# A change to a kernel

A Trainium2 kernel in raw Bass. Each change is traced through the code before it is run; then its result is given, and at the end why.

## The inputs

From the reference program:

~~~python
D_MODEL = 1024
BATCH = 1
SEQ = 1024
DEPTH = 1
HEAD_DIM = 64
N_Q_HEADS = D_MODEL // HEAD_DIM
N_KV_HEADS = 2
GQA_GROUP = N_Q_HEADS // N_KV_HEADS
WINDOW = 128
ATTN_WIDTH = N_Q_HEADS * HEAD_DIM
KV_WIDTH = N_KV_HEADS * HEAD_DIM
N_BUCKETS = 32
MAX_DISTANCE = 128
SGU_WIDTH = D_MODEL
SGU_GROUPS = 8
SGU_GROUP_DIM = SGU_WIDTH // SGU_GROUPS
CHUNK = 128
N_BRANCHES = 2
EPS = 1e-6
NEG_INF = -1e30
SPLITS = (ATTN_WIDTH, KV_WIDTH, KV_WIDTH, ATTN_WIDTH, SGU_WIDTH, SGU_WIDTH, SGU_WIDTH, D_MODEL, D_MODEL)
IN_COLS = 2 * ATTN_WIDTH + 2 * KV_WIDTH + 3 * SGU_WIDTH + N_BRANCHES * D_MODEL
kernel_name = "hybrid_swa_sink_gmlp_gated_block"
_drawn_inputs = setup_inputs
def setup_inputs(seed: int = 0) -> dict:
    key = jax.random.key(seed)
    ks = jax.random.split(key, 16)
    f32 = jnp.float32
    nrm = lambda k, shape, s: jax.random.normal(k, shape, f32) * s
    return {
        "x": nrm(ks[0], (BATCH, SEQ, D_MODEL), 1.0),
        "rel_bias": nrm(ks[1], (N_BUCKETS, N_Q_HEADS), 0.5),
        "pre_norm": 1.0 + nrm(ks[2], (DEPTH, D_MODEL), 0.05),
        "post_norm": 1.0 + nrm(ks[3], (DEPTH, D_MODEL), 0.05),
        "w_in": nrm(ks[4], (DEPTH, D_MODEL, IN_COLS), D_MODEL ** -0.5),
        "sinks": nrm(ks[5], (DEPTH, N_Q_HEADS), 0.5),
        "sgu_ln_g": 1.0 + nrm(ks[6], (DEPTH, SGU_WIDTH), 0.05),
        "sgu_ln_b": nrm(ks[7], (DEPTH, SGU_WIDTH), 0.02),
        "w_spatial": nrm(ks[8], (DEPTH, SGU_GROUPS, CHUNK, CHUNK), CHUNK ** -0.5),
        "b_spatial": 1.0 + nrm(ks[9], (DEPTH, SGU_GROUPS, CHUNK), 0.1),
        "w_branch_a": nrm(ks[10], (DEPTH, ATTN_WIDTH, D_MODEL), ATTN_WIDTH ** -0.5),
        "w_branch_b": nrm(ks[11], (DEPTH, SGU_WIDTH, D_MODEL), SGU_WIDTH ** -0.5),
        "w_out": nrm(ks[12], (DEPTH, D_MODEL, D_MODEL), D_MODEL ** -0.5),
    }
def setup_inputs(seed=0):
    import zlib
    import numpy as np
    out = dict(_drawn_inputs(seed))
    spreads = {}
    factors = {'sinks': 8.0, 'sgu_ln_g': 2.929, 'sgu_ln_b': 7.314}
    for name, (base, spread) in spreads.items():
        noise = np.random.default_rng([zlib.crc32(name.encode()), seed]).standard_normal(out[name].shape)
        drawn = base * np.exp(spread * noise) if base else spread * noise
        out[name] = __import__('jax').numpy.asarray(drawn.astype(out[name].dtype))
    for name, factor in factors.items():
        out[name] = (out[name] * factor).astype(out[name].dtype)
    return out
~~~

## The kernel

This version passes the check below. Parts that the changes do not touch are left out, as marked.

~~~python
import numpy as np
import concourse.bass as bass
from concourse import mybir
from contextlib import ExitStack
P = 128
D_MODEL = 1024
SEQ = 1024
HEAD_DIM = 64
N_HEADS = D_MODEL // HEAD_DIM
N_KV = 2
KT = D_MODEL // P
NT = SEQ // P
HALF = 512
N_BUCKETS = 32
MAX_DISTANCE = 128
WINDOW = 128
EPS = 1e-6
NEG_INF = -1e30
PAIRS = N_HEADS // 2
PAIRS_PER_KV = PAIRS // N_KV
Q_COL = 0
K_COL = Q_COL + D_MODEL
V_COL = K_COL + N_KV * HEAD_DIM
GA_COL = V_COL + N_KV * HEAD_DIM
U_COL = GA_COL + D_MODEL
VB_COL = U_COL + D_MODEL
GB_COL = VB_COL + D_MODEL
MGA_COL = GB_COL + D_MODEL
MGB_COL = MGA_COL + D_MODEL
N_U = NT
N_MB = N_U + 2 * KT
N_KVU = N_MB + 2 * KT
N_ATT = N_KVU + 2
N_YA = N_ATT + 3 * PAIRS
N_OUT = N_YA + KT
BIAS_ROW = 3 * P
WARM_UP = 24
def bucket_runs():
    dist = np.arange(WINDOW)
    exact = N_BUCKETS // 2
    large = exact + (np.log(np.maximum(dist, exact) / exact)
                     / np.log(MAX_DISTANCE / exact) * (N_BUCKETS - exact)).astype(np.int32)
    bucket = np.where(dist < exact, dist, np.minimum(large, N_BUCKETS - 1))
    return [(int(b), int(np.argmax(bucket == b)), int(np.sum(bucket <= b))) for b in np.unique(bucket)]
class Chain:
    def __init__(self, eng, sem):
        self.eng, self.sem, self.base, self.k = eng, sem, 0, 0
    def link(self, ins):
        self.k += 1
        ins.then_inc(self.sem, 1)
        self.eng.wait_ge(self.sem, self.base + self.k)
    def at(self, base):
        self.base, self.k = base, 0
def build(nc, x, rel_bias, pre_norm, post_norm, w_in, sinks, sgu_ln_g, sgu_ln_b,
# ... lines 55 to 58 left out
    ACT = mybir.ActivationFunctionType
    ALU = mybir.AluOpType
# ... lines 61 to 64 left out
    mix_d = nc.dram_tensor("mix_d", [KT, P, SEQ], f32)
    acc_d = nc.dram_tensor("acc_d", [KT, P, SEQ], f32)
    sig_d = nc.dram_tensor("sig_d", [KT, P, SEQ], f32)
    bias_d = nc.dram_tensor("bias_d", [N_HEADS, BIAS_ROW], f32)
    skew_d = nc.dram_tensor("skew_d", [N_HEADS, P, BIAS_ROW], f32)
    with ExitStack() as ctx:
        def sb(name, shape, dt=f32, scope=ctx):
            return scope.enter_context(nc.sbuf_tensor(name, shape, dt))
        def sem(name):
            return ctx.enter_context(nc.semaphore(name))
# ... lines 75 to 85 left out
        ident = sb("ident", [P, P])
# ... lines 87 to 106 left out
        with ExitStack() as s0:
# ... lines 108 to 111 left out
            bs_b = sb("bs_b", [P, KT * P], f32, s0)
            mix_b = [sb(f"mix_b{b}", [P, KT * P], f32, s0) for b in range(2)]
            vn_hi = sb("vn_hi", [P, D_MODEL], f32r, s0)
            vn_lo = sb("vn_lo", [P, D_MODEL], f32r, s0)
            ws_hi = sb("ws_hi", [P, KT * P], f32r, s0)
            ws_lo = sb("ws_lo", [P, KT * P], f32r, s0)
        with ExitStack() as s1:
            k_hi = sb("k_hi", [P, N_KV * SEQ], f32r, s1)
            k_lo = sb("k_lo", [P, N_KV * SEQ], f32r, s1)
# ... lines 121 to 131 left out
        acc = [ctx.enter_context(nc.psum_tensor(f"acc{b}", [P, 1024], f32)) for b in range(2)]
        ps_t = ctx.enter_context(nc.psum_tensor("ps_t", [P, 1024], f32))
        ps_m = ctx.enter_context(nc.psum_tensor("ps_m", [P, 1024], f32))
# ... lines 135 to 137 left out
        unit_done = sem("unit_done")
        acc_free = [sem(f"acc_free{b}") for b in range(2)]
        x_in = [sem(f"x_in{b}") for b in range(2)]
        pre_in, ln_in, bs_in, wsp_in = sem("pre_in"), sem("ln_in"), sem("bs_in"), sem("wsp_in")
# ... lines 142 to 147 left out
        ht_in = [sem(f"ht_in{b}") for b in range(2)]
        vb_in = [sem(f"vb_in{b}") for b in range(4)]
        vb_lo_dve, vb_lo_pool = sem("vb_lo_dve"), sem("vb_lo_pool")
        wsh_ok, wsl_ok = sem("wsh_ok"), sem("wsl_ok")
        vg_ok, var_ok, lnr_ok, vn_ok = sem("vg_ok"), sem("var_ok"), sem("lnr_ok"), sem("vn_ok")
        vnh_ok, vnl_ok = sem("vnh_ok"), sem("vnl_ok")
        mix_done, mix_ok = sem("mix_done"), sem("mix_ok")
        mix_out = [sem(f"mix_out{b}") for b in range(2)]
        mix_in, gelu_ok, gate_t_ok, um_ok, prod_ok = sem("mix_in"), sem("gelu_ok"), sem("gate_t_ok"), sem("um_ok"), sem("prod_ok")
        ghi_ok, g_ready = sem("ghi_ok"), sem("g_ready")
# ... lines 158 to 177 left out
        def stand_alone(eng):
            eng.sem_inc(waited, 1)
        def tile(buf, i, n=SEQ):
            return buf[:, bass.ds(i * n, n)]
        def col3(buf, i):
            return buf[:, :].rearrange("p (k s) -> p k s", k=KT)[:, :, bass.ds(i * P, P)]
        def k3(buf):
            return buf[:, :].rearrange("p (k s) -> p k s", k=KT)
        land = (raw[0], raw[1], buf_t, buf_a)
        vb_by_pool = (2, 4, 6)
        vb_by_dve = tuple(k for k in range(KT) if k not in vb_by_pool)
        def wo_land(s):
            return raw[s % 2] if s < 6 else x_r[s % 2]
        def wait_wo(eng, s):
            if s in (5, 7):
                eng.wait_ge(wo_lo_dve, 1 if s == 5 else 2)
            else:
                eng.wait_ge(lo_done, N_OUT + (s if s < 5 else 5) + 1)
        def wait_vb_lo(eng, k):
            if k in vb_by_pool:
                eng.wait_ge(vb_lo_pool, vb_by_pool.index(k) + 1)
            else:
                eng.wait_ge(vb_lo_dve, vb_by_dve.index(k) + 1)
        def half(c, i=0, s=0):
            return c // 2 + (s // 2) * i if s else c // 2
        @block.sync
        def _(sp):
            def load_raw(n, b, src, col):
                sp.wait_ge(hi_done, n - 1)
                stand_alone(sp)
                sp.wait_ge(lo_done, n - 1)
                stand_alone(sp)
                sp.dma_start(raw[b][:, :].rearrange("p (k c) -> p k c", c=P),
                             src[:, :, bass.ds(col, P)]).then_inc(raw_in[b], 16)
            def load_x(t, b):
                sp.dma_start(x_b[b][:, :], x[0, bass.ds(t * P, P), :]).then_inc(x_in[b], 16)
            def load_vb(k):
                if k >= 4:
                    wait_vb_lo(sp, k - 4)
                sp.dma_start(land[k % 4][:, :], w_in_t[:, k, VB_COL:VB_COL + D_MODEL]).then_inc(vb_in[k % 4], 16)
            def copy_h(t, b):
                sp.wait_ge(hs_lo, t + 1)
                stand_alone(sp)
                for src, dst in ((w_hi[b], ht_hi), (w_lo[b], ht_lo)):
                    sp.dma_start(col3(dst, t).bitcast(f32), k3(src).bitcast(f32)).then_inc(ht_in[b], 16)
            load_x(0, 0)
            sp.dma_start(pre_b[:, :], pre_norm[0:1, :].to_broadcast([P, D_MODEL])).then_inc(pre_in, 16)
# ... lines 225 to 234 left out
            sp.dma_start(lnb_b[:, :], sgu_ln_b[0:1, :].to_broadcast([P, D_MODEL])).then_inc(ln_in, 16)
            sp.dma_start(bs_b[:, :], b_spatial.rearrange("a g t -> a (g t)").to_broadcast([P, KT * P])).then_inc(bs_in, 16)
            sp.dma_start(sink_b[:, :], sinks[0:1, :].to_broadcast([P, N_HEADS])).then_inc(sink_in, 16)
            sp.dma_start(rel_t[:, :], rel_bias.rearrange("b h -> h b"), allow_slow_non_contiguous=True).then_inc(rel_in, 16)
            def spill_mix(t, b):
                sp.wait_ge(mix_ok, t + 1)
                stand_alone(sp)
                sp.dma_start(mix_d[:, :, bass.ds(t * P, P)].rearrange("g p s -> p g s"),
                             mix_b[b][:, :].rearrange("p (g s) -> p g s", g=KT)).then_inc(mix_out[b], 16)
            def next_x(t, b):
                sp.wait_ge(tr_done, t)
                load_x(t, b)
                copy_h(t - 2, b)
# ... lines 248 to 264 left out
            def load_mix(g):
                sp.dma_start(buf_b[:, :], mix_d[bass.ds(g, 1), :, :].rearrange("a p s -> p (a s)")).then_inc(mix_in, 16)
            for b in range(2):
                sp.wait_ge(mix_out[b], 16 * (1 + NT // 2))
            load_mix(0)
            sp.wait_ge(bias_made, 1)
# ... lines 271 to 288 left out
            def load_pair(p, i, r, last):
                    n = N_ATT + 3 * r + 6 * i
                    load_raw(n + 1, 1 - r, w_in_t, GA_COL + p * P)
                    load_raw(n + 2, r, w_in_t, MGA_COL + p * P)
                    sp.wait_ge(scores_used, 8 * p + 1)
                    sp.dma_start(bias_t[:, :].rearrange("p (h j) -> p h j", h=2),
                                 bass.AP(skew_d, p * (2 * P * BIAS_ROW) + (P - 1),
                                         [[BIAS_ROW - 1, P], [P * BIAS_ROW, 2], [1, 2 * P]])).then_inc(bias_in, 16)
                    if not last:
                        load_raw(n + 3, 1 - r, w_in_t, Q_COL + (p + 1) * P)
# ... lines 299 to 306 left out
            def load_wo(s, signal):
                hf, kk = s // 4, s % 4
                sp.dma_start(wo_land(s)[:, :].rearrange("p (k c) -> p k c", k=2),
                             w_out_t[:, 2 * kk:2 * kk + 2, hf * HALF:(hf + 1) * HALF]).then_inc(signal, 16)
# ... lines 311 to 324 left out
            def load_res(t, b):
                sp.dma_start(x_r[b][:, :], x[0, bass.ds(t * P, P), :]).then_inc(xr_in[b], 16)
            def store(t, b):
                sp.wait_ge(y_ok, t + 1)
                sp.dma_start(out[0, bass.ds(t * P, P), :], (buf_a, buf_b)[b][:, :]).then_inc(y_out[b], 16)
            def store_last():
                for hf in range(2):
                    sp.wait_ge(y_ok, NT + hf)
                    cols = slice(hf * HALF, (hf + 1) * HALF)
                    sp.dma_start(out[0, SEQ - P:SEQ, cols], buf_b[:, cols]).then_inc(y_out[1], 16)
# ... lines 335 to 346 left out
        def _(pe):
            def products(b, lh, ll, rh, rl):
                ops = []
                for k in range(KT):
                    for l, r, kind in ((lh, rh, 0), (lh, rl, 1), (ll, rh, 2)):
                        for hf in range(2):
                            ops.append((acc[b][:, hf * HALF:(hf + 1) * HALF], l[:, k * P:(k + 1) * P],
                                        r[:, k * SEQ + hf * HALF:k * SEQ + (hf + 1) * HALF],
                                        k == 0 and kind == 0, k == KT - 1 and kind == 2))
                return ops
            def run(ops):
                last = None
                for o, l, r, a, z in ops:
                    last = nc.tensor.matmul(o, l, r, start=a, stop=z, skip_group_check=True)
                return last
            def start_unit(n, hn, b):
                pe.wait_ge(lo_done, n + 1)
                pe.wait_ge(acc_free[b], hn)
            def unit(n, hn, b, rh, rl):
                start_unit(n, hn, b)
                run(products(b, w_hi[b], w_lo[b], rh, rl)).then_inc(unit_done, 1)
            def transpose_h(t, b):
                pe.wait_ge(h_ok, t + 1)
                for k in range(KT):
                    last = nc.tensor.transpose(ps_t[:, k * P:(k + 1) * P], x_b[b][:, k * P:(k + 1) * P], ident[:, :])
                last.then_inc(tr_done, 1)
            def mix(t):
                pe.wait_ge(vnl_ok, t + 1)
                if not (isinstance(t, int) and t == 0):
                    pe.wait_ge(mix_ok, t)
                for g in range(KT):
                    c = slice(g * P, (g + 1) * P)
                    nc.tensor.matmul(ps_m[:, c], vn_hi[:, c], ws_hi[:, c], start=True, stop=False, skip_group_check=True)
                    nc.tensor.matmul(ps_m[:, c], vn_hi[:, c], ws_lo[:, c], start=False, stop=False, skip_group_check=True)
                    last = nc.tensor.matmul(ps_m[:, c], vn_lo[:, c], ws_hi[:, c], start=False, stop=True, skip_group_check=True)
                last.then_inc(mix_done, 1)
            def vb_unit(t, b, mixes=True, more=True):
                pe.wait_ge(hs_lo, t + 1)
                ops = products(b, w_hi[b], w_lo[b], g_hi, g_lo)
                run(ops[:12])
                if mixes:
                    mix(t - 2)
                run(ops[12:22])
                if more:
                    transpose_h(t + 1, 1 - b)
                run(ops[22:]).then_inc(unit_done, 1)
            def unit_with_mix(n, b, t):
                start_unit(n, half(n), b)
                ops = products(b, w_hi[b], w_lo[b], ht_hi, ht_lo)
                run(ops[:12])
                mix(t)
                run(ops[12:]).then_inc(unit_done, 1)
            pe.wait_ge(const_ok, 1)
            for _ in range(WARM_UP):
                nc.tensor.transpose(ps_m[:, 0:P], ident[:, :], ident[:, :])
            transpose_h(0, 0)
            pe.wait_ge(hs_lo, 1)
            ops = products(0, w_hi[0], w_lo[0], g_hi, g_lo)
            for k in range(KT):
                wait_vb_lo(pe, k)
# ... lines 407 to 409 left out
                if k == 5:
# ... lines 411 to 414 left out
                    last_w.then_inc(tr_done, 1)
            last.then_inc(unit_done, 1)
            vb_unit(1, 1, mixes=False)
            pe.wait_ge(wsl_ok, 1)
            vb_unit(2, 0)
            with pe.Fori(1, NT // 2 - 1) as i:
# ... lines 421 to 423 left out
            for b in range(2):
                pe.wait_ge(ht_in[b], 16 * NT)
            unit_with_mix(N_U, 0, NT - 2)
            unit_with_mix(N_U + 1, 1, NT - 1)
# ... lines 428 to 447 left out
                def scores(blk):
                    s = 8 * p + blk
                    if blk == 0:
                        pe.wait_ge(acc_free[r], q_rows)
                    pe.wait_ge(scores_used, s + 1)
                    lo = P if blk == 0 else 0
                    kc = kv * SEQ + (blk - 1) * P
                    for h in range(2):
                        for kbuf, a in ((k_hi, True), (k_lo, False)):
                            last = nc.tensor.matmul(ps_s[:, h * 256 + lo:(h + 1) * 256], q_st[h][:, blk * P:(blk + 1) * P],
                                                    kbuf[:, kc + lo:kc + 256], start=a, stop=not a, skip_group_check=True)
                    last.then_inc(scores_ok, 1)
                def transpose_p(blk):
                    s = 8 * p + blk
                    pe.wait_ge(prob_ok, s + 1)
                    if blk > 0:
                        pe.wait_ge(ptl_ok, s)
                    for h in range(2):
                        for kb in ((1,) if blk == 0 else (0, 1)):
                            c0 = (2 * h + kb) * P
                            last = nc.tensor.transpose(ps_p[:, c0:c0 + P], prob[blk % 3][:, c0:c0 + P], ident[:, :])
                    last.then_inc(pt_done, 1)
# ... lines 470 to 486 left out
                def start_ya(j):
                    start_unit(N_YA + j, half(N_YA), j)
                    if j == 0:
                        pe.wait_ge(g_ready, 2 * KT - 1)
# ... lines 491 to 530 left out
            def out_half(t, b, hf, ks=range(KT), first=False):
                rh, rl = ((wo_hi, wo_lo) if hf == 0 else (g_hi[:, 0:KT * HALF], g_hi[:, KT * HALF:2 * KT * HALF]))
                for k in ks:
                    if first and k % 2 == 0:
                        wait_wo(pe, 4 * hf + k // 2)
                    for l, r, kind in ((w_hi[b], rh, 0), (w_hi[b], rl, 1), (w_lo[b], rh, 2)):
                        last = nc.tensor.matmul(acc[b][:, hf * HALF:(hf + 1) * HALF], l[:, k * P:(k + 1) * P],
                                                r[:, k * HALF:(k + 1) * HALF], start=(k == 0 and kind == 0),
                                                stop=(k == KT - 1 and kind == 2), skip_group_check=True)
                return last
            def out_start(n_copies, ht, b):
                pe.wait_ge(mt_hi, n_copies)
                pe.wait_ge(mt_lo, n_copies)
                pe.wait_ge(acc_free[b], half(N_OUT, ht, 2))
# ... lines 545 to 554 left out
            with pe.Fori(1, NT // 2 - 1) as i:
                for b in range(2):
                    out_start(2 * i + b + 3, i, b)
                    out_half(2 * i + b, b, 0)
                    out_half(2 * i + b, b, 1).then_inc(unit_done, 1)
            for b in range(2):
                t = NT - 2 + b
                out_start(t + 3, NT // 2 - 1, b)
                last = out_half(t, b, 0)
                if b:
                    last.then_inc(half_done, 1)
                out_half(t, b, 1).then_inc(unit_done, 1)
        @block.scalar
        def _(act):
            def split_hi(n, hn, b, dst=None):
                act.wait_ge(raw_in[b], 16 * (hn + 1 - N_U // 2))
                act.wait_ge(unit_done, n - 1)
                nc.scalar.activation(w_hi[b][:, :] if dst is None else dst, raw[b][:, :], ACT.Copy).then_inc(hi_done, 1)
            def vb_hi(k):
                act.wait_ge(vb_in[k % 4], 16 * (k // 4 + 1))
                nc.scalar.activation(tile(g_hi, k), land[k % 4][:, :], ACT.Copy).then_inc(hi_done, 1)
            def square_x(t, ht, b):
                act.wait_ge(x_in[b], 16 * (ht + 1))
                nc.scalar.activation(junk[:, :], x_b[b][:, :], ACT.Square, accum_out=ssq[:, b:b + 1]).then_inc(ssq_ok, 1)
            def h_hi(t, n_tr, b):
                act.wait_ge(tr_done, n_tr)
                nc.scalar.activation(w_hi[b][:, :], ps_t[:, :], ACT.Copy).then_inc(hs_hi, 1)
            def gelu_v(t, b):
                act.wait_ge(unit_done, t + 1)
                nc.scalar.activation(buf_a[:, :], acc[b][:, :], ACT.Gelu).then_inc(acc_free[b], 1)
            def vn_split(t):
                act.wait_ge(vn_ok, t + 1)
                nc.scalar.activation(vn_hi[:, :], buf_a[:, :], ACT.Copy).then_inc(vnh_ok, 1)
            for b in range(2):
                act.sem_inc(mix_out[b], 16)
            act.sem_inc(spill_out, 16)
            act.sem_inc(lo_done, N_U)
            square_x(0, 0, 0)
            vb_hi(0)
            vb_hi(1)
            h_hi(0, 1, 0)
            vb_hi(2)
            square_x(1, 0, 1)
            for k in range(3, KT):
                vb_hi(k)
            h_hi(1, 2, 1)
            act.wait_ge(tr_done, 3)
            nc.scalar.activation(ws_hi[:, :], ps_m[:, :], ACT.Copy).then_inc(wsh_ok, 1)
            wait_vb_lo(act, KT - 1)
            gelu_v(0, 0)
            with act.Fori(0, NT // 2 - 1) as i:
                for b in (1, 0):
                    t = 2 * i + 2 - b
                    square_x(t + 1, i + 1, 1 - b)
                    act.wait_ge(ht_in[1 - b], 32 * (i + 1))
                    h_hi(t + 1, t + 3, 1 - b)
                    vn_split(t - 1)
                    act.wait_ge(vnl_ok, t)
                    gelu_v(t, b)
            act.wait_ge(mix_done, NT - 2)
            vn_split(NT - 2)
            act.wait_ge(ht_in[0], 16 * NT)
            split_hi(N_U, half(N_U), 0)
            act.wait_ge(vnl_ok, NT - 1)
            gelu_v(NT - 1, 1)
            act.wait_ge(ht_in[1], 16 * NT)
            split_hi(N_U + 1, half(N_U + 1), 1)
            act.wait_ge(mix_done, NT - 1)
            vn_split(NT - 1)
            act.wait_ge(vnl_ok, NT)
            with act.Fori(0, KT) as g:
                n = N_U + 2 * g
                act.wait_ge(unit_done, n + 1)
                nc.scalar.activation(buf_a[:, :], acc[0][:, :], ACT.Gelu).then_inc(acc_free[0], 1)
                split_hi(n + 2, half(N_U + 2, g, 2), 0)
                act.wait_ge(unit_done, n + 2)
                act.wait_ge(um_ok, g + 1)
                nc.scalar.activation(buf_t[:, :], acc[1][:, :], ACT.Tanh, scale=0.5).then_inc(gate_t_ok, 1)
                split_hi(n + 3, half(N_U + 3, g, 2), 1)
                act.wait_ge(prod_ok, g + 1)
                nc.scalar.activation(tile(g_hi, g), buf_t[:, :], ACT.Copy).then_inc(ghi_ok, 1)
            act.wait_ge(g_ready, KT)
            with act.Fori(0, KT) as j:
                n = N_MB + 2 * j
                act.wait_ge(unit_done, n + 1)
                act.wait_ge(acc_free[1], half(N_MB, j, 2))
                nc.scalar.activation(buf_t[:, :], acc[0][:, :], ACT.Tanh, scale=0.5).then_inc(acc_free[0], 1)
# ... lines 642 to 644 left out
                act.dma_start(acc_d[bass.ds(j, 1), :, :].rearrange("a p s -> p (a s)"), buf_a[:, :]).then_inc(spill_out, 16)
            act.wait_ge(unit_done, N_KVU + 1)
            act.wait_ge(spill_out, 16 * (1 + KT))
            nc.scalar.activation(buf_a[:, :], acc[0][:, :], ACT.Copy).then_inc(acc_free[0], 1)
            split_hi(N_ATT, half(N_ATT), 0)
            act.wait_ge(acc_free[0], half(N_KVU) + 1)
# ... lines 651 to 659 left out
            def q_split(p, n0, hn, r):
                act.wait_ge(unit_done, n0 + 1)
                nc.scalar.activation(q_st[0][0:64, :], acc[r][0:64, :], ACT.Copy).then_inc(q_hi_ok, 1)
                nc.scalar.activation(q_st[1][64:128, :], acc[r][64:128, :], ACT.Copy).then_inc(q_hi_ok, 1)
                split_hi(n0 + 2, hn, r)
# ... lines 665 to 724 left out
            def load_merge(j):
                act.dma_start(buf_t[:, :], sig_d[bass.ds(j, 1), :, :].rearrange("a p s -> p (a s)")).then_inc(sigr_in, 16)
                act.dma_start(buf_a[:, :], acc_d[bass.ds(j, 1), :, :].rearrange("a p s -> p (a s)")).then_inc(accr_in, 16)
            def merged_hi(j):
                act.wait_ge(mrg_ok, j + 1)
                nc.scalar.activation(tile(ht_hi, j), buf_b[:, :], ACT.Copy).then_inc(mhi_ok, 1)
# ... lines 731 to 740 left out
            def split_out(s):
                r = N_OUT + s
                if s < 6:
                    act.wait_ge(raw_in[r % 2], 16 * (r // 2 + 1 - N_U // 2))
                else:
                    act.wait_ge(wo_in[s - 6], 16)
                if s >= 4:
                    act.wait_ge(unit_done, N_OUT)
                nc.scalar.activation(tile(wo_hi if s < 4 else g_hi, s % 4), wo_land(s)[:, :], ACT.Copy).then_inc(hi_done, 1)
            def tile_hi(t, b, k0=0, k1=KT):
                act.wait_ge(unit_done, N_OUT + t - 1)
                nc.scalar.activation(w_hi[b][:, k0 * P:k1 * P].rearrange("p (k s) -> p k s", k=k1 - k0),
                                     ht_hi[:, :].bitcast(f32).rearrange("p (k s) -> p k s", k=KT)[:, k0:k1, bass.ds(t * P, P)],
                                     ACT.Copy).then_inc(mt_hi, 1)
# ... lines 755 to 765 left out
            def square_out(t, b, cols=slice(0, D_MODEL), acc_to=None):
                nc.scalar.activation(junk[:, cols], acc[b][:, cols], ACT.Square,
                                     accum_out=ssq[:, b:b + 1] if acc_to is None else acc_to).then_inc(osq_ok, 1)
# ... lines 769 to 773 left out
            with act.Fori(0, NT // 2 - 1) as i:
                for b in range(2):
                    t = 2 * i + b
                    act.wait_ge(mt_hi, t + 4)
                    act.wait_ge(unit_done, N_OUT + t + 1)
                    square_out(t, b)
                    tile_hi(t + 2, b)
            act.wait_ge(osq_ok, NT - 2)
            act.wait_ge(unit_done, N_OUT + NT - 1)
            square_out(NT - 2, 0)
            for hf in range(2):
# ... lines 785 to 787 left out
                else:
                    act.wait_ge(unit_done, N_OUT + NT)
                square_out(NT - 1, 1, slice(hf * HALF, (hf + 1) * HALF), ssq_h[:, hf:hf + 1])
        @block.gpsimd
        def _(pool):
            def split_lo(n, b):
                pool.wait_ge(hi_done, n + 1)
                nc.gpsimd.tensor_tensor(w_lo[b][:, :], raw[b][:, :], w_hi[b][:, :].bitcast(f32), ALU.subtract).then_inc(lo_done, 1)
            def split_lo_to(n, src, dst, hi):
                pool.wait_ge(hi_done, n + 1)
                nc.gpsimd.tensor_tensor(dst, src[:, :], hi.bitcast(f32), ALU.subtract).then_inc(lo_done, 1)
            def rsqrt_h(t, b):
                pool.wait_ge(msq_ok, t + 1)
                nc.gpsimd.tensor_tensor(rstd[:, b:b + 1], msq[:, b:b + 1], neg_half[:, :], ALU.pow).then_inc(rstd_ok, 1)
            def rsqrt_ln(t):
                pool.wait_ge(var_ok, t + 1)
                nc.gpsimd.tensor_tensor(ln_rstd[:, :], var_eps[:, :], neg_half[:, :], ALU.pow).then_inc(lnr_ok, 1)
            def vn_low(t):
                pool.wait_ge(vnh_ok, t + 1)
                nc.gpsimd.tensor_tensor(vn_lo[:, :], buf_a[:, :], vn_hi[:, :].bitcast(f32), ALU.subtract).then_inc(vnl_ok, 1)
            nc.gpsimd.memset(neg_half[:, :], -0.5).then_inc(pool_own, 1)
            nc.gpsimd.memset(ident[:, :], 0.0).then_inc(pool_own, 1)
            pool.wait_ge(pool_own, 2)
            nc.gpsimd.affine_select(out=ident[:, :], in_=ident[:, :], compare_op=ALU.not_equal, fill=1.0, base=0,
                                    pattern=[[-1, P]], channel_multiplier=1).then_inc(const_ok, 1)
            rsqrt_h(0, 0)
            def vb_lo(k):
                pool.wait_ge(hi_done, k + 1)
                nc.gpsimd.tensor_tensor(tile(g_lo, k), land[k % 4][:, :], tile(g_hi, k).bitcast(f32), ALU.subtract).then_inc(vb_lo_pool, 1)
            rsqrt_h(1, 1)
            vb_lo(vb_by_pool[0])
            vb_lo(vb_by_pool[1])
            pool.wait_ge(wsp_in, 16)
            nc.gpsimd.affine_select(out=buf_b[:, :].rearrange("p (g s) -> p g s", g=KT),
                                    in_=buf_b[:, :].rearrange("p (g s) -> p g s", g=KT), compare_op=ALU.is_ge, fill=0.0,
                                    base=0, pattern=[[0, KT], [-1, P]], channel_multiplier=1).then_inc(wsp_ok, 1)
            vb_lo(vb_by_pool[2])
            with pool.Fori(0, NT // 2 - 1) as i:
                for b in (1, 0):
                    t = 2 * i + 2 - b
                    rsqrt_h(t + 1, 1 - b)
                    rsqrt_ln(t - 1)
                    vn_low(t - 1)
            rsqrt_ln(NT - 2)
            vn_low(NT - 2)
            split_lo(N_U, 0)
            rsqrt_ln(NT - 1)
            split_lo(N_U + 1, 1)
            vn_low(NT - 1)
            pool.wait_ge(rel_in, 16)
            nc.gpsimd.memset(bias_row[:, :], NEG_INF / HEAD_DIM ** -0.5).then_inc(pool_own, 1)
            pool.wait_ge(pool_own, 3)
            for bucket, d0, d1 in bucket_runs():
                last = nc.gpsimd.tensor_scalar(bias_row[:, 2 * P - d1:2 * P - d0],
# ... lines 842 to 849 left out
            split_lo(N_ATT + 2, 0)
            def pair(p, i, c, r, final=False):
                n0 = c + 6 * i
                for k in range(8):
                    s = 8 * p + k
                    lo = P if k == 0 else 0
                    pool.wait_ge(inv_ok, s + 1)
                    stand_alone(pool)
                    for h in range(2):
# ... lines 859 to 882 left out
            def split_out(s):
                r = N_OUT + s
                if s < 4:
                    split_lo_to(r, wo_land(s), tile(wo_lo, s), tile(wo_hi, s))
                else:
                    split_lo_to(r, wo_land(s), tile(g_hi, s), tile(g_hi, s - 4))
            for s in range(4):
                split_out(s)
            def rsqrt_out(t, b):
                pool.wait_ge(oms_ok, t + 1)
                nc.gpsimd.tensor_tensor(rstd[:, b:b + 1], msq[:, b:b + 1], neg_half[:, :], ALU.pow).then_inc(ors_ok, 1)
            for s in (4, 6):
                split_out(s)
# ... lines 896 to 899 left out
        def _(dve):
            own = Chain(dve, dve_own)
            def mean_sq(t, b):
                dve.wait_ge(ssq_ok, t + 1)
                nc.vector.tensor_scalar(msq[:, b:b + 1], ssq[:, b:b + 1], 1.0 / D_MODEL, EPS, ALU.mult, ALU.add).then_inc(msq_ok, 1)
            def norm_h(t, b):
                dve.wait_ge(rstd_ok, t + 1)
                nc.vector.scalar_tensor_tensor(out=x_b[b][:, :], in0=x_b[b][:, :], scalar=rstd[:, b:b + 1],
                                               in1=pre_b[:, :], op0=ALU.mult, op1=ALU.mult).then_inc(h_ok, 1)
            def h_lo(t, b):
                dve.wait_ge(hs_hi, t + 1)
                nc.vector.tensor_tensor(w_lo[b][:, :], ps_t[:, :], w_hi[b][:, :].bitcast(f32), ALU.subtract).then_inc(hs_lo, 1)
            def mix_read(t, ht, b):
                dve.wait_ge(mix_done, t + 1)
                dve.wait_ge(mix_out[b], 16 * (ht + 1))
                nc.vector.tensor_tensor(mix_b[b][:, :], ps_m[:, :], bs_b[:, :], ALU.add).then_inc(mix_ok, 1)
            def layer_norm(t, ht, b):
                dve.wait_ge(acc_free[b], ht + 1)
                for hf in range(2):
                    last = nc.vector.bn_stats(bn6[:, 6 * hf:6 * hf + 6], buf_a[:, hf * HALF:(hf + 1) * HALF])
                own.link(last)
                stand_alone(dve)
                own.link(nc.vector.bn_aggr(mean_var[:, :], bn6[:, :].rearrange("p (a s) -> p a s", s=6)))
                nc.vector.tensor_scalar(var_eps[:, :], mean_var[:, 1:2], EPS, None, ALU.add).then_inc(var_ok, 1)
                dve.wait_ge(lnr_ok, t + 1)
                own.link(nc.vector.tensor_scalar(buf_a[:, :], buf_a[:, :], mean_var[:, 0:1], ln_rstd[:, 0:1],
                                                 ALU.subtract, ALU.mult))
                own.link(nc.vector.tensor_tensor(buf_a[:, :], buf_a[:, :], lng_b[:, :], ALU.mult))
                nc.vector.tensor_tensor(buf_a[:, :], buf_a[:, :], lnb_b[:, :], ALU.add).then_inc(vn_ok, 1)
            LN_LINKS = 4
            def vb_lo(k):
                dve.wait_ge(hi_done, k + 1)
                nc.vector.tensor_tensor(tile(g_lo, k), land[k % 4][:, :], tile(g_hi, k).bitcast(f32), ALU.subtract).then_inc(vb_lo_dve, 1)
            def step(t, ht, b, mixes=True):
                mean_sq(t + 1, 1 - b)
                norm_h(t + 1, 1 - b)
                layer_norm(t - 1, ht, 1 - b)
                if mixes:
                    mix_read(t - 2, ht - b, b)
                h_lo(t + 1, 1 - b)
            mean_sq(0, 0)
            dve.wait_ge(pre_in, 16)
            norm_h(0, 0)
            vb_lo(0)
            vb_lo(1)
            h_lo(0, 0)
            mean_sq(1, 1)
            norm_h(1, 1)
            vb_lo(3)
            vb_lo(5)
            vb_lo(7)
            h_lo(1, 1)
            dve.wait_ge(wsh_ok, 1)
            nc.vector.tensor_tensor(ws_lo[:, :], ps_m[:, :], ws_hi[:, :].bitcast(f32), ALU.subtract).then_inc(wsl_ok, 1)
            dve.wait_ge(ln_in, 32)
            dve.wait_ge(bs_in, 16)
            step(1, 0, 1, mixes=False)
            step(2, 0, 0)
            with dve.Fori(1, NT // 2 - 1) as i:
                own.at(2 * LN_LINKS * i)
                for b in (1, 0):
                    step(2 * i + 2 - b, i, b)
            own.at(LN_LINKS * (NT - 2))
            layer_norm(NT - 2, NT // 2 - 1, 0)
            mix_read(NT - 3, NT // 2 - 2, 1)
            layer_norm(NT - 1, NT // 2 - 1, 1)
            mix_read(NT - 2, NT // 2 - 1, 0)
            mix_read(NT - 1, NT // 2 - 1, 1)
            with dve.Fori(0, KT) as g:
                dve.wait_ge(acc_free[0], half(N_U + 2, g, 2))
                dve.wait_ge(mix_in, 16 * (g + 1))
                nc.vector.tensor_tensor(buf_a[:, :], buf_a[:, :], buf_b[:, :], ALU.mult).then_inc(um_ok, 1)
                dve.wait_ge(gate_t_ok, g + 1)
                nc.vector.scalar_tensor_tensor(out=buf_t[:, :], in0=buf_t[:, :], scalar=1.0, in1=acc[1][:, :],
                                               op0=ALU.add, op1=ALU.mult).then_inc(acc_free[1], 1)
                dve.wait_ge(um_ok, g + 1)
                dve.wait_ge(acc_free[1], half(N_U + 2, g, 2))
# ... lines 977 to 979 left out
                dve.wait_ge(ghi_ok, g + 1)
                nc.vector.tensor_tensor(tile(g_lo, g), buf_t[:, :], tile(g_hi, g).bitcast(f32), ALU.subtract).then_inc(g_ready, 1)
            base = own.base + own.k
            with dve.Fori(0, KT) as j:
                own.at(base + j)
                dve.wait_ge(acc_free[0], half(N_MB + 2, j, 2))
                own.link(nc.vector.tensor_scalar(buf_t[:, :], buf_t[:, :], 0.5, 0.5, ALU.mult, ALU.add))
                dve.wait_ge(unit_done, N_MB + 2 + 2 * j)
                dve.wait_ge(spill_out, 16 * (j + 1))
                nc.vector.tensor_tensor(buf_a[:, :], acc[1][:, :], buf_t[:, :], ALU.mult).then_inc(acc_free[1], 1)
# ... lines 990 to 1007 left out
            def q_lo(p, r):
                dve.wait_ge(q_hi_ok, 2 * p + 1)
                nc.vector.tensor_tensor(q_st[0][64:128, :], acc[r][0:64, :], q_st[0][0:64, :].bitcast(f32), ALU.subtract)
                dve.wait_ge(q_hi_ok, 2 * p + 2)
                nc.vector.tensor_tensor(q_st[1][0:64, :], acc[r][64:128, :], q_st[1][64:128, :].bitcast(f32),
                                        ALU.subtract).then_inc(acc_free[r], 1)
# ... lines 1014 to 1076 left out
            def tile_lo(t, b, k0=0, k1=KT):
                dve.wait_ge(unit_done, N_OUT + t - 1)
                nc.vector.tensor_copy(w_lo[b][:, k0 * P:k1 * P].rearrange("p (k s) -> p k s", k=k1 - k0),
                                      ht_lo[:, :].bitcast(f32).rearrange("p (k s) -> p k s", k=KT)[:, k0:k1, bass.ds(t * P, P)]
                                      ).then_inc(mt_lo, 1)
            def merge(j, i, b):
                    dve.wait_ge(unit_done, N_YA + 1 + b + 2 * i)
                    dve.wait_ge(sigr_in, 16 * (j + 1))
                    nc.vector.tensor_tensor(buf_b[:, :], acc[b][:, :], buf_t[:, :], ALU.mult).then_inc(acc_free[b], 1)
                    dve.wait_ge(acc_free[b], half(N_YA + 2, i, 2))
                    dve.wait_ge(accr_in, 16 * (j + 1))
                    nc.vector.tensor_tensor(buf_b[:, :], buf_b[:, :], buf_a[:, :], ALU.add).then_inc(mrg_ok, 1)
                    dve.wait_ge(mhi_ok, j + 1)
                    nc.vector.tensor_tensor(tile(ht_lo, j), buf_b[:, :], tile(ht_hi, j).bitcast(f32), ALU.subtract).then_inc(g_ready, 1)
# ... lines 1091 to 1107 left out
            def weigh(b, cols=slice(0, D_MODEL)):
                return nc.vector.tensor_tensor(ys[b][:, cols], acc[b][:, cols], buf_t[:, cols], ALU.mult).then_inc(yw_ok, 1)
            def mean_sq_out(b):
                nc.vector.tensor_scalar(msq[:, b:b + 1], ssq[:, b:b + 1], 1.0 / D_MODEL, EPS, ALU.mult, ALU.add).then_inc(oms_ok, 1)
            def norm_out(b, cols=slice(0, D_MODEL)):
                nc.vector.scalar_tensor_tensor(out=ys[b][:, cols], in0=ys[b][:, cols], scalar=rstd[:, b:b + 1],
                                               in1=x_r[b][:, cols], op0=ALU.mult, op1=ALU.add).then_inc(y_ok, 1)
            def out_tile(t, b, ht, first):
                if not first:
                    dve.wait_ge(y_out[b], 16 * ht)
                dve.wait_ge(osq_ok, t + 1)
                mean_sq_out(b)
                nc.vector.tensor_tensor(ys[b][:, :], acc[b][:, :], buf_t[:, :], ALU.mult).then_inc(acc_free[b], 1)
                dve.wait_ge(acc_free[b], N_OUT // 2 + 1 + ht)
                dve.wait_ge(xr_in[b], 16 * (ht + 1))
                dve.wait_ge(ors_ok, t + 1)
                norm_out(b)
# ... lines 1125 to 1146 left out
INPUTS = ("x", "rel_bias", "pre_norm", "post_norm", "w_in", "sinks", "sgu_ln_g", "sgu_ln_b", "w_spatial",
          "b_spatial", "w_branch_a", "w_branch_b", "w_out")
def kernel(**inputs):
# ... lines 1150 to 1153 left out
    for name in INPUTS:
        a = np.ascontiguousarray(inputs[name])
        arrays["in_" + name] = a
        args.append(nc.dram_tensor("in_" + name, a.shape, mybir.dt.from_np(a.dtype), kind="ExternalInput").ap())
    args.append(nc.dram_tensor("out", inputs["x"].shape, mybir.dt.float32, kind="ExternalOutput").ap())
# ... lines 1159 to 1162 left out
~~~

## The check

Each version is built for the chip and then run in the instruction-level simulator with its race detector on. The run must end, and the outputs must be finite and agree with the reference within bounds. A version can fail by a data race, a semaphore race, a deadlock, NaN or inf, wrong values, a read of memory that it has not written, or a refusal by the build. The simulator fills memory that was never written with NaN and refuses most reads of bytes that still belong to an earlier tile.

## Change 1, to the kernel above

~~~diff
--- before.py
+++ after.py
@@ -113,8 +113,7 @@
             mix_b = [sb(f"mix_b{b}", [P, KT * P], f32, s0) for b in range(2)]
             vn_hi = sb("vn_hi", [P, D_MODEL], f32r, s0)
             vn_lo = sb("vn_lo", [P, D_MODEL], f32r, s0)
-            ws_hi = sb("ws_hi", [P, KT * P], f32r, s0)
-            ws_lo = sb("ws_lo", [P, KT * P], f32r, s0)
+            ws_st = sb("ws_st", [P, KT * 2 * P], f32r, s0)
         with ExitStack() as s1:
             k_hi = sb("k_hi", [P, N_KV * SEQ], f32r, s1)
             k_lo = sb("k_lo", [P, N_KV * SEQ], f32r, s1)
@@ -151,7 +150,7 @@
         wsh_ok, wsl_ok = sem("wsh_ok"), sem("wsl_ok")
         vg_ok, var_ok, lnr_ok, vn_ok = sem("vg_ok"), sem("var_ok"), sem("lnr_ok"), sem("vn_ok")
         vnh_ok, vnl_ok = sem("vnh_ok"), sem("vnl_ok")
-        mix_done, mix_ok = sem("mix_done"), sem("mix_ok")
+        mix_done, mix_lo_out, mix_ok, mix_biased = sem("mix_done"), sem("mix_lo_out"), sem("mix_ok"), sem("mix_biased")
         mix_out = [sem(f"mix_out{b}") for b in range(2)]
         mix_in, gelu_ok, gate_t_ok, um_ok, prod_ok = sem("mix_in"), sem("gelu_ok"), sem("gate_t_ok"), sem("um_ok"), sem("prod_ok")
         ghi_ok, g_ready = sem("ghi_ok"), sem("g_ready")
@@ -183,6 +182,7 @@
             return buf[:, :].rearrange("p (k s) -> p k s", k=KT)[:, :, bass.ds(i * P, P)]
         def k3(buf):
             return buf[:, :].rearrange("p (k s) -> p k s", k=KT)
+        ws4 = ws_st[:, :].rearrange("p (g x t) -> p g x t", g=KT, x=2)
         land = (raw[0], raw[1], buf_t, buf_a)
         vb_by_pool = (2, 4, 6)
         vb_by_dve = tuple(k for k in range(KT) if k not in vb_by_pool)
@@ -237,7 +237,7 @@
             sp.dma_start(sink_b[:, :], sinks[0:1, :].to_broadcast([P, N_HEADS])).then_inc(sink_in, 16)
             sp.dma_start(rel_t[:, :], rel_bias.rearrange("b h -> h b"), allow_slow_non_contiguous=True).then_inc(rel_in, 16)
             def spill_mix(t, b):
-                sp.wait_ge(mix_ok, t + 1)
+                sp.wait_ge(mix_biased, t + 1)
                 stand_alone(sp)
                 sp.dma_start(mix_d[:, :, bass.ds(t * P, P)].rearrange("g p s -> p g s"),
                              mix_b[b][:, :].rearrange("p (g s) -> p g s", g=KT)).then_inc(mix_out[b], 16)
@@ -376,9 +376,11 @@
                     pe.wait_ge(mix_ok, t)
                 for g in range(KT):
                     c = slice(g * P, (g + 1) * P)
-                    nc.tensor.matmul(ps_m[:, c], vn_hi[:, c], ws_hi[:, c], start=True, stop=False, skip_group_check=True)
-                    nc.tensor.matmul(ps_m[:, c], vn_hi[:, c], ws_lo[:, c], start=False, stop=False, skip_group_check=True)
-                    last = nc.tensor.matmul(ps_m[:, c], vn_lo[:, c], ws_hi[:, c], start=False, stop=True, skip_group_check=True)
+                    o = (ps_m, ps_t)[g // 4][:, g % 4 * 2 * P:(g % 4 + 1) * 2 * P]
+                    nc.tensor.matmul(o, vn_hi[:, c], ws_st[:, g * 2 * P:(g + 1) * 2 * P], start=True, stop=False,
+                                     skip_group_check=True)
+                    last = nc.tensor.matmul(o[:, 0:P], vn_lo[:, c], ws_st[:, g * 2 * P:g * 2 * P + P], start=False, stop=True,
+                                            skip_group_check=True)
                 last.then_inc(mix_done, 1)
             def vb_unit(t, b, mixes=True, more=True):
                 pe.wait_ge(hs_lo, t + 1)
@@ -386,10 +388,12 @@
                 run(ops[:12])
                 if mixes:
                     mix(t - 2)
-                run(ops[12:22])
+                run(ops[12:24])
                 if more:
+                    if mixes:
+                        pe.wait_ge(mix_ok, t - 1)
                     transpose_h(t + 1, 1 - b)
-                run(ops[22:]).then_inc(unit_done, 1)
+                run(ops[24:]).then_inc(unit_done, 1)
             def unit_with_mix(n, b, t):
                 start_unit(n, half(n), b)
                 ops = products(b, w_hi[b], w_lo[b], ht_hi, ht_lo)
@@ -397,9 +401,12 @@
                 mix(t)
                 run(ops[12:]).then_inc(unit_done, 1)
             pe.wait_ge(const_ok, 1)
-            for _ in range(WARM_UP):
-                nc.tensor.transpose(ps_m[:, 0:P], ident[:, :], ident[:, :])
+            def warm_up(n):
+                for _ in range(n):
+                    nc.tensor.transpose(ps_m[:, 0:P], ident[:, :], ident[:, :])
+            warm_up(WARM_UP)
             transpose_h(0, 0)
+            warm_up(WARM_UP)
             pe.wait_ge(hs_lo, 1)
             ops = products(0, w_hi[0], w_lo[0], g_hi, g_lo)
             for k in range(KT):
@@ -582,6 +589,13 @@
             def gelu_v(t, b):
                 act.wait_ge(unit_done, t + 1)
                 nc.scalar.activation(buf_a[:, :], acc[b][:, :], ACT.Gelu).then_inc(acc_free[b], 1)
+            def mix_copy(t, ht, b):
+                act.wait_ge(mix_done, t + 1)
+                act.wait_ge(mix_out[b], 16 * (ht + 1))
+                for q, ps in enumerate((ps_m, ps_t)):
+                    last = nc.scalar.activation(mix_b[b][:, q * HALF:(q + 1) * HALF].rearrange("p (g t) -> p g t", g=4),
+                                                ps[:, :].rearrange("p (g x t) -> p g x t", g=4, x=2)[:, :, 1, :], ACT.Copy)
+                last.then_inc(mix_lo_out, 1)
             def vn_split(t):
                 act.wait_ge(vn_ok, t + 1)
                 nc.scalar.activation(vn_hi[:, :], buf_a[:, :], ACT.Copy).then_inc(vnh_ok, 1)
@@ -591,27 +605,32 @@
             act.sem_inc(lo_done, N_U)
             square_x(0, 0, 0)
             vb_hi(0)
+            h_hi(0, 1, 0)
             vb_hi(1)
-            h_hi(0, 1, 0)
             vb_hi(2)
             square_x(1, 0, 1)
             for k in range(3, KT):
                 vb_hi(k)
             h_hi(1, 2, 1)
             act.wait_ge(tr_done, 3)
-            nc.scalar.activation(ws_hi[:, :], ps_m[:, :], ACT.Copy).then_inc(wsh_ok, 1)
+            nc.scalar.activation(ws4[:, :, 0, :], ps_m[:, :].rearrange("p (g t) -> p g t", g=KT), ACT.Copy).then_inc(wsh_ok, 1)
             wait_vb_lo(act, KT - 1)
             gelu_v(0, 0)
-            with act.Fori(0, NT // 2 - 1) as i:
+            def step(t, ht, b, mixes=True):
+                square_x(t + 1, ht + 1, 1 - b)
+                if mixes:
+                    mix_copy(t - 2, ht - b, b)
+                act.wait_ge(ht_in[1 - b], 32 * (ht + 1))
+                h_hi(t + 1, t + 3, 1 - b)
+                vn_split(t - 1)
+                act.wait_ge(vnl_ok, t)
+                gelu_v(t, b)
+            step(1, 0, 1, mixes=False)
+            step(2, 0, 0)
+            with act.Fori(1, NT // 2 - 1) as i:
                 for b in (1, 0):
-                    t = 2 * i + 2 - b
-                    square_x(t + 1, i + 1, 1 - b)
-                    act.wait_ge(ht_in[1 - b], 32 * (i + 1))
-                    h_hi(t + 1, t + 3, 1 - b)
-                    vn_split(t - 1)
-                    act.wait_ge(vnl_ok, t)
-                    gelu_v(t, b)
-            act.wait_ge(mix_done, NT - 2)
+                    step(2 * i + 2 - b, i, b)
+            mix_copy(NT - 3, NT // 2 - 2, 1)
             vn_split(NT - 2)
             act.wait_ge(ht_in[0], 16 * NT)
             split_hi(N_U, half(N_U), 0)
@@ -619,9 +638,10 @@
             gelu_v(NT - 1, 1)
             act.wait_ge(ht_in[1], 16 * NT)
             split_hi(N_U + 1, half(N_U + 1), 1)
-            act.wait_ge(mix_done, NT - 1)
+            mix_copy(NT - 2, NT // 2 - 1, 0)
             vn_split(NT - 1)
             act.wait_ge(vnl_ok, NT)
+            mix_copy(NT - 1, NT // 2 - 1, 1)
             with act.Fori(0, KT) as g:
                 n = N_U + 2 * g
                 act.wait_ge(unit_done, n + 1)
@@ -802,6 +822,9 @@
             def rsqrt_ln(t):
                 pool.wait_ge(var_ok, t + 1)
                 nc.gpsimd.tensor_tensor(ln_rstd[:, :], var_eps[:, :], neg_half[:, :], ALU.pow).then_inc(lnr_ok, 1)
+            def mix_bias(t, b):
+                pool.wait_ge(mix_ok, t + 1)
+                nc.gpsimd.tensor_tensor(mix_b[b][:, :], mix_b[b][:, :], bs_b[:, :], ALU.add).then_inc(mix_biased, 1)
             def vn_low(t):
                 pool.wait_ge(vnh_ok, t + 1)
                 nc.gpsimd.tensor_tensor(vn_lo[:, :], buf_a[:, :], vn_hi[:, :].bitcast(f32), ALU.subtract).then_inc(vnl_ok, 1)
@@ -822,18 +845,27 @@
                                     in_=buf_b[:, :].rearrange("p (g s) -> p g s", g=KT), compare_op=ALU.is_ge, fill=0.0,
                                     base=0, pattern=[[0, KT], [-1, P]], channel_multiplier=1).then_inc(wsp_ok, 1)
             vb_lo(vb_by_pool[2])
-            with pool.Fori(0, NT // 2 - 1) as i:
+            pool.wait_ge(bs_in, 16)
+            def step(t, b, mixes=True):
+                rsqrt_h(t + 1, 1 - b)
+                rsqrt_ln(t - 1)
+                if mixes:
+                    mix_bias(t - 2, b)
+                vn_low(t - 1)
+            step(1, 1, mixes=False)
+            step(2, 0)
+            with pool.Fori(1, NT // 2 - 1) as i:
                 for b in (1, 0):
-                    t = 2 * i + 2 - b
-                    rsqrt_h(t + 1, 1 - b)
-                    rsqrt_ln(t - 1)
-                    vn_low(t - 1)
+                    step(2 * i + 2 - b, b)
             rsqrt_ln(NT - 2)
+            mix_bias(NT - 3, 1)
             vn_low(NT - 2)
             split_lo(N_U, 0)
             rsqrt_ln(NT - 1)
             split_lo(N_U + 1, 1)
             vn_low(NT - 1)
+            mix_bias(NT - 2, 0)
+            mix_bias(NT - 1, 1)
             pool.wait_ge(rel_in, 16)
             nc.gpsimd.memset(bias_row[:, :], NEG_INF / HEAD_DIM ** -0.5).then_inc(pool_own, 1)
             pool.wait_ge(pool_own, 3)
@@ -909,11 +941,14 @@
             def h_lo(t, b):
                 dve.wait_ge(hs_hi, t + 1)
                 nc.vector.tensor_tensor(w_lo[b][:, :], ps_t[:, :], w_hi[b][:, :].bitcast(f32), ALU.subtract).then_inc(hs_lo, 1)
-            def mix_read(t, ht, b):
-                dve.wait_ge(mix_done, t + 1)
-                dve.wait_ge(mix_out[b], 16 * (ht + 1))
-                nc.vector.tensor_tensor(mix_b[b][:, :], ps_m[:, :], bs_b[:, :], ALU.add).then_inc(mix_ok, 1)
-            def layer_norm(t, ht, b):
+            def mix_read(t, b):
+                dve.wait_ge(mix_lo_out, t + 1)
+                for q, ps in enumerate((ps_m, ps_t)):
+                    part = mix_b[b][:, q * HALF:(q + 1) * HALF].rearrange("p (g t) -> p g t", g=4)
+                    last = nc.vector.tensor_tensor(part, ps[:, :].rearrange("p (g x t) -> p g x t", g=4, x=2)[:, :, 0, :],
+                                                   part, ALU.add)
+                last.then_inc(mix_ok, 1)
+            def ln_stats(ht, b):
                 dve.wait_ge(acc_free[b], ht + 1)
                 for hf in range(2):
                     last = nc.vector.bn_stats(bn6[:, 6 * hf:6 * hf + 6], buf_a[:, hf * HALF:(hf + 1) * HALF])
@@ -921,6 +956,7 @@
                 stand_alone(dve)
                 own.link(nc.vector.bn_aggr(mean_var[:, :], bn6[:, :].rearrange("p (a s) -> p a s", s=6)))
                 nc.vector.tensor_scalar(var_eps[:, :], mean_var[:, 1:2], EPS, None, ALU.add).then_inc(var_ok, 1)
+            def ln_apply(t):
                 dve.wait_ge(lnr_ok, t + 1)
                 own.link(nc.vector.tensor_scalar(buf_a[:, :], buf_a[:, :], mean_var[:, 0:1], ln_rstd[:, 0:1],
                                                  ALU.subtract, ALU.mult))
@@ -933,16 +969,17 @@
             def step(t, ht, b, mixes=True):
                 mean_sq(t + 1, 1 - b)
                 norm_h(t + 1, 1 - b)
-                layer_norm(t - 1, ht, 1 - b)
+                ln_stats(ht, 1 - b)
                 if mixes:
-                    mix_read(t - 2, ht - b, b)
+                    mix_read(t - 2, b)
+                ln_apply(t - 1)
                 h_lo(t + 1, 1 - b)
             mean_sq(0, 0)
             dve.wait_ge(pre_in, 16)
             norm_h(0, 0)
             vb_lo(0)
+            h_lo(0, 0)
             vb_lo(1)
-            h_lo(0, 0)
             mean_sq(1, 1)
             norm_h(1, 1)
             vb_lo(3)
@@ -950,7 +987,9 @@
             vb_lo(7)
             h_lo(1, 1)
             dve.wait_ge(wsh_ok, 1)
-            nc.vector.tensor_tensor(ws_lo[:, :], ps_m[:, :], ws_hi[:, :].bitcast(f32), ALU.subtract).then_inc(wsl_ok, 1)
+            ws4f = ws_st[:, :].bitcast(f32).rearrange("p (g x t) -> p g x t", g=KT, x=2)
+            nc.vector.tensor_tensor(ws4[:, :, 1, :], ps_m[:, :].rearrange("p (g t) -> p g t", g=KT),
+                                    ws4f[:, :, 0, :], ALU.subtract).then_inc(wsl_ok, 1)
             dve.wait_ge(ln_in, 32)
             dve.wait_ge(bs_in, 16)
             step(1, 0, 1, mixes=False)
@@ -960,11 +999,13 @@
                 for b in (1, 0):
                     step(2 * i + 2 - b, i, b)
             own.at(LN_LINKS * (NT - 2))
-            layer_norm(NT - 2, NT // 2 - 1, 0)
-            mix_read(NT - 3, NT // 2 - 2, 1)
-            layer_norm(NT - 1, NT // 2 - 1, 1)
-            mix_read(NT - 2, NT // 2 - 1, 0)
-            mix_read(NT - 1, NT // 2 - 1, 1)
+            ln_stats(NT // 2 - 1, 0)
+            mix_read(NT - 3, 1)
+            ln_apply(NT - 2)
+            ln_stats(NT // 2 - 1, 1)
+            ln_apply(NT - 1)
+            mix_read(NT - 2, 0)
+            mix_read(NT - 1, 1)
             with dve.Fori(0, KT) as g:
                 dve.wait_ge(acc_free[0], half(N_U + 2, g, 2))
                 dve.wait_ge(mix_in, 16 * (g + 1))
~~~

### Trace

1. The hunks in order.
 - SBUF: `ws_hi` and `ws_lo` (two of [128, 1024]) become `ws_st` [128, 2048] f32r, the same bytes.
 - Semaphores: `mix_lo_out` and `mix_biased` are new.
 - View `ws4` (g, x, t) over `ws_st`.
 - SP: `spill_mix` waits on `mix_biased`.
 - PE `mix`: two matmuls per group, of 256 and 128 columns, into `ps_m` (g 0–3) and `ps_t` (g 4–7). `vb_unit`: cut at 24, with a wait on `mix_ok`. Second warm-up into `ps_m`.
 - ACT: `mix_copy`, `h_hi(0)` moved ahead of `vb_hi(1)`, the loop recut as `step`, two `mix_done` waits removed.
 - Pool: `mix_bias`, a `bs_in` wait, the loop recut.
 - DVE: `mix_read` rewritten, `layer_norm` split in two, `h_lo(0)` earlier, `ws_lo` write moved into `ws_st`, the tail reordered.

2. Layout of `ws_st`. ACT writes `ws4[:, :, 0, :]` and DVE writes `ws4[:, :, 1, :]`, so group g holds hi in columns 256g..256g+127 and lo in the next 128. PE reads `ws_st[:, g*2*P:(g+1)*2*P]` and then `g*2*P:g*2*P+P`: hi|lo, then hi. DVE reads hi through `ws4f` after `wsh_ok`, and PE waits `wsl_ok` 1 before `vb_unit(2, 0)`, the first to mix. No reader remains of the old names in the printed lines. All 2048 columns are written first.

3. PSUM accumulation. For g=0, `o` is `ps_m[:, 0:256]`, g=1 is 256:512 in the same bank, g=2 and 3 the second bank, and g=4–7 repeat this in `ps_t`. Does g=1's `start=True` destroy g=0? The Trainium skill says that it clears the bank's written bits but not its data. g=0's second matmul was already issued, and PE matmuls complete in program order. That second matmul adds on columns 0:128, whose bits its own start has just set. Result: x=0 holds vn_hi·ws_hi + vn_lo·ws_hi, x=1 holds vn_hi·ws_lo. Adding both gives the old three terms. No 256-column output crosses a bank.

4. The halves. `mix_copy` q=0 reads x=1 of `ps_m` as (4,128) into `mix_b` columns 0:512; q=1 reads `ps_t` into 512:1024. `mix_read` adds x=0 to the same parts, and Pool adds `bs_b`. One PSUM input per DVE instruction, fp32 outputs in SBUF; Pool touches SBUF only. Legal operands and matching shapes.

5. `ps_t` now also takes the `mix` outputs: can `mix` overwrite an h tile not yet read? `vb_unit(2)` begins with `pe.wait_ge(hs_lo, t + 1)` = 3, so h(2) was read by `h_lo`, which itself followed `hs_hi`. Then `mix(0)` writes `ps_t`. Next `transpose_h(3)` comes after `pe.wait_ge(mix_ok, 1)`, which DVE gives after `mix_lo_out` 1, so both readers are done. At t=4: `hs_lo` 5, `mix(2)`, then `mix_ok` 3. At t=7 there is no transpose. `mix(6)` in `unit_with_mix` waits `mix_ok` 6, meaning tile 5 is read, and h(7) was released by `hs_lo` 8. For t=1, no mix precedes `transpose_h(2)`, and `hs_lo` 2 frees h(1). Closed in both directions.

6. Bank conflicts between readers. ACT's copies and DVE's adds share banks, but `dve.wait_ge(mix_lo_out, t + 1)` orders them; both increments sit on the last of two instructions on in-order queues. `h_hi(t+1)` on ACT waits for `tr_done` t+3, which follows `mix_ok`. The second warm-up writes `ps_m` while `ps_t` is being read: different banks, and the spatial transposes come later on PE.

7. `mix_b` reuse. Tile 0: `mix_out[0]` ≥ 16, met by ACT's own `sem_inc`. Tile 2: `step(4,1,0)` asks 32, the spill of tile 0. Tile 5: 48, spills 1 and 3. Tiles 6 and 7: 64 each. A spill follows `mix_biased`, which follows Pool's read and write, so ACT's next write is ordered after Pool, DVE and the DMA. Only one spill per semaphore is in flight, because the next tile's copy waits for the previous spill's full count. SP's final 16·5 still matches.

8. Middle trip t=4: is there a cycle? ACT `mix_copy(2)` needs `mix_done` 3, PE `vb_unit(4)`, which needs `hs_lo` 5 and `vnl_ok` 3, both from step 3. DVE does `norm_h(5)`, `ln_stats` on gelu(3), already done, then `mix_read(2)`. That lets PE transpose h(5), and lets Pool, after `rsqrt_ln(3)`, run `mix_bias(2)`. `ln_apply(3)` needs `lnr_ok` 4, given by Pool before `mix_bias`. ACT's `vn_split(3)` follows, then Pool's `vn_low(3)`. No circle.

9. Tail. Pool runs `rsqrt_ln(6)`, `mix_bias(5)`, `vn_low(6)`, `split_lo(8)`, `rsqrt_ln(7)`, `split_lo(9)`, `vn_low(7)`, `mix_bias(6)`, `mix_bias(7)`. ACT's `mix_copy(6)` needs `mix(6)` in unit 8: `lo_done` 9, `vnl_ok` 7, `mix_ok` 6, all available before it. DVE `ln_apply(7)` stands before `mix_read(6)`, so `vn_split(7)` after `mix_copy(6)` finds `vn_ok` 8. `mix(7)` needs `mix_ok` 7 and `vnl_ok` 8, both reachable; `vn_low(7)` precedes `mix_bias(6)`, so nothing waits back on it.

10. Could SP block this? `mix_biased` 7 now follows `split_lo(9)`, so raw load 9 must not stand behind spill 6 on SP. Lines 248–264 are left out (pair: `spill_mix(6)` and `load_raw(9)`); load 9 needs only `hi_done` 8 and `lo_done` 8, early values, but its place is unseen. For the loop, the dependence of later h tiles on earlier spills already existed through DVE's `mix_out` wait before `h_lo`.

11. Removed waits. `mix_done` NT-2 and NT-1 guarded `vn_hi`; `mix_copy(5)` and `mix_copy(6)` wait for exactly 6 and 7 in the same places. The DVE chain keeps two links in each of `ln_stats` and `ln_apply`, four per tile, so `LN_LINKS` holds. `var_eps` is rewritten only after `ln_apply` saw `lnr_ok`.

12. Start-up reorder. `h_hi(0)` needs `tr_done` 1, which needs `norm_h(0)`, ahead of `vb_lo(0)` on DVE; `hi_done` indices keep their order 0, 1, 2. Pool's `bs_in` wait comes after all its `vb_lo`, so any vb load ahead of that DMA on SP is served. `bs_b` is thus landed before its first Pool read.

13. Weighing: the riskiest new access is `mix` writing `ps_t` between two h tiles, closed by `hs_lo` before it and `pe.wait_ge(mix_ok, t - 1)` after it. The one thing not visible is SP's order at the tail, a possible deadlock without printed support. The forecast is a pass.

Verdict before the run: it passes the check (chance of passing: 87 in 100).

### Result

The version passed the check.

## Why change 1 passed

A near version was refused by the build:

~~~text
AssertionError: tensor_tensor: in0 and in1 cannot both be in PSUM; an instruction reads at most one non-scalar input from PSUM (copy one to SBUF first)
  line 918, in build: @block.vector
  line 985, in _: step(2, 0, 0)
  line 963, in step: mix_read(t - 2, ht - b, b)
  line 936, in mix_read: last = nc.vector.tensor_tensor(
~~~

From that version to this one (the hunks that bear on the fault; 2 others are left out):

~~~diff
--- before.py
+++ after.py
@@ -151,5 +151,5 @@
         vg_ok, var_ok, lnr_ok, vn_ok = sem("vg_ok"), sem("var_ok"), sem("lnr_ok"), sem("vn_ok")
         vnh_ok, vnl_ok = sem("vnh_ok"), sem("vnl_ok")
-        mix_done, mix_ok, mix_biased = sem("mix_done"), sem("mix_ok"), sem("mix_biased")
+        mix_done, mix_lo_out, mix_ok, mix_biased = sem("mix_done"), sem("mix_lo_out"), sem("mix_ok"), sem("mix_biased")
         mix_out = [sem(f"mix_out{b}") for b in range(2)]
         mix_in, gelu_ok, gate_t_ok, um_ok, prod_ok = sem("mix_in"), sem("gelu_ok"), sem("gate_t_ok"), sem("um_ok"), sem("prod_ok")
@@ -590,4 +590,11 @@
                 act.wait_ge(unit_done, t + 1)
                 nc.scalar.activation(buf_a[:, :], acc[b][:, :], ACT.Gelu).then_inc(acc_free[b], 1)
+            def mix_copy(t, ht, b):
+                act.wait_ge(mix_done, t + 1)
+                act.wait_ge(mix_out[b], 16 * (ht + 1))
+                for q, ps in enumerate((ps_m, ps_t)):
+                    last = nc.scalar.activation(mix_b[b][:, q * HALF:(q + 1) * HALF].rearrange("p (g t) -> p g t", g=4),
+                                                ps[:, :].rearrange("p (g x t) -> p g x t", g=4, x=2)[:, :, 1, :], ACT.Copy)
+                last.then_inc(mix_lo_out, 1)
             def vn_split(t):
                 act.wait_ge(vn_ok, t + 1)
@@ -610,14 +617,19 @@
             wait_vb_lo(act, KT - 1)
             gelu_v(0, 0)
-            with act.Fori(0, NT // 2 - 1) as i:
+            def step(t, ht, b, mixes=True):
+                square_x(t + 1, ht + 1, 1 - b)
+                if mixes:
+                    mix_copy(t - 2, ht - b, b)
+                act.wait_ge(ht_in[1 - b], 32 * (ht + 1))
+                h_hi(t + 1, t + 3, 1 - b)
+                vn_split(t - 1)
+                act.wait_ge(vnl_ok, t)
+                gelu_v(t, b)
+            step(1, 0, 1, mixes=False)
+            step(2, 0, 0)
+            with act.Fori(1, NT // 2 - 1) as i:
                 for b in (1, 0):
-                    t = 2 * i + 2 - b
-                    square_x(t + 1, i + 1, 1 - b)
-                    act.wait_ge(ht_in[1 - b], 32 * (i + 1))
-                    h_hi(t + 1, t + 3, 1 - b)
-                    vn_split(t - 1)
-                    act.wait_ge(vnl_ok, t)
-                    gelu_v(t, b)
-            act.wait_ge(mix_done, NT - 2)
+                    step(2 * i + 2 - b, i, b)
+            mix_copy(NT - 3, NT // 2 - 2, 1)
             vn_split(NT - 2)
             act.wait_ge(ht_in[0], 16 * NT)
@@ -627,7 +639,8 @@
             act.wait_ge(ht_in[1], 16 * NT)
             split_hi(N_U + 1, half(N_U + 1), 1)
-            act.wait_ge(mix_done, NT - 1)
+            mix_copy(NT - 2, NT // 2 - 1, 0)
             vn_split(NT - 1)
             act.wait_ge(vnl_ok, NT)
+            mix_copy(NT - 1, NT // 2 - 1, 1)
             with act.Fori(0, KT) as g:
                 n = N_U + 2 * g
@@ -929,12 +942,10 @@
                 dve.wait_ge(hs_hi, t + 1)
                 nc.vector.tensor_tensor(w_lo[b][:, :], ps_t[:, :], w_hi[b][:, :].bitcast(f32), ALU.subtract).then_inc(hs_lo, 1)
-            def mix_read(t, ht, b):
-                dve.wait_ge(mix_done, t + 1)
-                dve.wait_ge(mix_out[b], 16 * (ht + 1))
+            def mix_read(t, b):
+                dve.wait_ge(mix_lo_out, t + 1)
                 for q, ps in enumerate((ps_m, ps_t)):
-                    halves = ps[:, :].rearrange("p (g x t) -> p g x t", g=4, x=2)
-                    last = nc.vector.tensor_tensor(
-                        mix_b[b][:, q * HALF:(q + 1) * HALF].rearrange("p (g t) -> p g t", g=4),
-                        halves[:, :, 0, :], halves[:, :, 1, :], ALU.add)
+                    part = mix_b[b][:, q * HALF:(q + 1) * HALF].rearrange("p (g t) -> p g t", g=4)
+                    last = nc.vector.tensor_tensor(part, ps[:, :].rearrange("p (g x t) -> p g x t", g=4, x=2)[:, :, 0, :],
+                                                   part, ALU.add)
                 last.then_inc(mix_ok, 1)
             def ln_stats(ht, b):
~~~

The easiest place to break was the add that folds the two halves of each group. The new 256-column matmul leaves vn_hi·ws_lo in the x=1 half of `ps_m` and `ps_t`, while x=0 holds the other two products, so both terms of the sum lie in PSUM.

The near version gave both to one instruction: `halves[:, :, 0, :], halves[:, :, 1, :], ALU.add`. The builder refused it: "in0 and in1 cannot both be in PSUM". The traceback names that call in `mix_read`, so the pair is certain. The rule that decides is the message's. The Trainium skill's PSUM page agrees on the limit and adds that trn2 would read the second input as zeros without an error, which would drop the vn_hi·ws_lo term (not run).

In this version ScalarE's `mix_copy` first moves x=1 into `mix_b`. `mix_read` then adds x=0 from PSUM to `part`, which is SBUF, so one PSUM input remains. `dve.wait_ge(mix_lo_out, t + 1)` orders the add after the copy and keeps the two engines out of one bank. The buffer-reuse wait `mix_out[b]` moved with the first write into `mix_copy`. `pe.wait_ge(mix_ok, t - 1)` holds the next h transposes until both reads of `ps_t` are done.

The trace in hindsight. The forecast was right. Step 4 decided it: "One PSUM input per DVE instruction" is the limit the near version broke, and steps 5 to 7 close the bank and buffer reuse that the wider matmul and the extra copy bring. Recounted: tile 5 asks 16·3 = 48, the initial 16 plus spills 1 and 3; tiles 6 and 7 ask 64; `mix_copy(5)` and `mix_copy(6)` wait for `mix_done` 6 and 7; four chain links per tile. Step 10 rested on left-out lines, the place of load 9 relative to spill 6 on SP; the pass settles that no deadlock follows there in the simulator.

To carry over. When a change splits a PSUM result into halves to be added, check that each VectorE `tensor_tensor` takes at most one of them from PSUM, and that the copy of the other half to SBUF is waited for before the add.
